# A change to a kernel

A Trainium2 kernel in raw Bass. Each change is traced through the code before it is run; then its result is given, and at the end why.

## The inputs

From the reference program:

~~~python
D_MODEL = 1024
BATCH = 1
SEQ = 128
DEPTH = 2
DEC_BATCH = 1
DEC_SEQ = 256
PAST_LEN = 128
GRID_W = 64
RW_HEADS = 4
RW_N = 64
RW_W = RW_HEADS * RW_N
RW_LORA_W = 64
RW_LORA_A = 64
RW_LORA_G = 128
RW_DIR = RW_LORA_W + RW_LORA_A + RW_LORA_G
RW_IN = 3 * RW_W + 2 * RW_DIR
RW_GN_EPS = 64e-5
GLA_HEADS = 4
GLA_DK = 32
GLA_DV = 64
GLA_QK = GLA_HEADS * GLA_DK
GLA_W = GLA_HEADS * GLA_DV
GLA_LORA = 16
GLA_DIR = GLA_LORA + GLA_W
GLA_IN = 2 * GLA_QK + GLA_W + 2 * GLA_DIR
GLA_TAU = 16.0
GLA_CHUNK = 64
DIFF_HEADS = 4
DIFF_D = 64
DIFF_W = DIFF_HEADS * 2 * DIFF_D
DIFF_IN = 3 * DIFF_W
Q_BLOCK = 128
ROPE_BASE = 10000.0
MIX_W = RW_W + GLA_W + DIFF_W
IN_W = RW_IN + GLA_IN + DIFF_IN
D_FF = 2816
N_MOD = 9
LN_EPS = 1e-5
NORM_EPS = 1e-6
ALPHA = (2 * DEPTH) ** 0.25
BETA = (8 * DEPTH) ** -0.25
F32 = jnp.float32
kernel_name = 'hybrid_rwkv7_gla_diffattn_dit_step'
~~~

The reference program's inputs, by name, type and shape:

~~~text
x_prompt: float32 [1, 128, 1024]
x_sample: float32 [1, 256, 1024]
state_rwkv: float32 [1, 2, 2, 4, 64, 64]
state_gla: float32 [1, 2, 2, 4, 32, 64]
cache_diff_k: float32 [1, 2, 128, 4, 128]
cache_diff_v: float32 [1, 2, 128, 4, 128]
c: float32 [1, 1024]
c_ctx: float32 [1024]
w_ada: float32 [2, 1024, 9216]
b_ada: float32 [2, 9216]
ln_g: float32 [2, 3, 1024]
ln_b: float32 [2, 3, 1024]
ffn_w_gate: float32 [2, 2, 1024, 2816]
ffn_w_up: float32 [2, 2, 1024, 2816]
ffn_w_down: float32 [2, 2, 2816, 1024]
w_in: float32 [2, 1024, 3872]
w_out: float32 [2, 1024, 1024]
rw_mu: float32 [2, 2, 1280]
rw_k_k: float32 [2, 256]
rw_k_a: float32 [2, 256]
rw_w0: float32 [2, 2, 256]
rw_w_up: float32 [2, 2, 64, 256]
rw_a0: float32 [2, 2, 256]
rw_a_up: float32 [2, 2, 64, 256]
rw_g_up: float32 [2, 2, 128, 256]
rw_r_k: float32 [2, 2, 4, 64]
rw_gn_g: float32 [2, 2, 256]
rw_gn_b: float32 [2, 2, 256]
gla_a_up: float32 [2, 2, 16, 128]
gla_a_b: float32 [2, 2, 128]
gla_gn_g: float32 [2, 64]
diff_lam: float32 [2, 4, 64]
diff_gn_g: float32 [2, 128]
~~~

## The kernel

This version passes the check below. Parts that the changes do not touch are left out, as marked.

~~~python
import math
from contextlib import ExitStack
import numpy as np
import concourse.bass as bass
from concourse import mybir
F32 = mybir.dt.float32
I32 = mybir.dt.int32
FR = mybir.dt.float32r
ALU = mybir.AluOpType
ACT = mybir.ActivationFunctionType
AX = mybir.AxisListType.X
P = 128
# ... lines 13 to 47 left out
CHW = 2048
RING = 6
N_ADA = 12
# ... lines 51 to 62 left out
N_CHUNKS = N_ADA + 2 * N_FFN + N_FEAT + N_TOKM + N_OUT
ADA_SLOTS = 2
HALVES = 2 * N_ADA
EARLY_HALVES = 4
def project_stream():
# ... lines 68 to 73 left out
    for c in range(N_TOKM):
        out.append(("tokm", c))
        if q < N_ADA:
# ... lines 77 to 168 left out
        self.eng, self.sem, self.n = eng, sem, 0
# ... lines 170 to 179 left out
        self.row, self.rounded_row, self.at, self.top = row, rounded_row, 0, 0
# ... lines 181 to 188 left out
def trunk_kernel(nc, x_in, c_in, consts, weights, w_ad, par_in, ln_in, row_in, bgate_in, rw_state_in, gla_state_in,
                 kc_in, vc_in, first_ada, ada_in, b_first, y_out, rw_out, gla_out, k_out, v_out, dumps=None):
    with ExitStack() as ctx:
# ... lines 192 to 194 left out
        def sem(name, lasting=False):
            s = ctx.enter_context(nc.semaphore(name))
            if not lasting:
                every.append(s)
            return s
# ... lines 200 to 248 left out
        put.at = h_mark
# ... lines 250 to 254 left out
        ada_ring = put(ADA_SLOTS * CHW).rearrange("p (s n) -> p s n", s=ADA_SLOTS)
        mod_row = put(3 * DM)
        cache_mark = put.at
        put.at = h_mark
        res_tmp = put(GROUPS * DM).rearrange("p (g n) -> p g n", g=GROUPS)
        put.at = ffn_mark
# ... lines 261 to 274 left out
        put.at = att_mark
# ... lines 276 to 280 left out
        put.at = cache_mark
        kc = put(HEADS * PAST).rearrange("p (h t) -> p h t", h=HEADS)
        vc = put(DIFF_W)
        put.at = diff_mark
# ... lines 285 to 290 left out
        put.at = diff_mark
# ... lines 292 to 303 left out
        put.at = 0
# ... lines 305 to 307 left out
        put.at = mixer_mark
# ... lines 309 to 321 left out
        put.at = 0
# ... lines 323 to 327 left out
        put.at = unit_mark
        m4 = put(3 * heads_all).rearrange("p (q g d h n) -> p q g d h n", q=3, g=GROUPS, d=2, h=HEADS)
        rsb = by_head()
        put.at = unit_mark
# ... lines 332 to 335 left out
        put.at = 0
        xz = put(2 * heads_all).rearrange("p (s g d h n) -> p s g d h n", s=2, g=GROUPS, d=2, h=HEADS)
        assert put.at <= ffn_mark
        put.at = 0
        mt = put(heads_all).rearrange("p (g c d i n) -> p g c d i n", g=GROUPS, c=2, d=2, i=2)
        kr_tok = by_head()
        put.at = ffn_mark + 2 * WPAD
        am = by_head()
        off = by_head()
        assert put.at <= ffn_mark + 10 * WPAD
        put.at = ffn_mark + 2 * WPAD
        be_tok = by_head()
        kh_tok = by_head()
        put.at = kr_mark
        qt = put(heads_all).rearrange("p (g c d i n) -> p g c d i n", g=GROUPS, c=2, d=2, i=2)
        assert put.at <= kr_mark + 4 * WPAD
        put.at = be_mark
        nu = by_head()
        nw = by_head()
        assert put.at <= unit_mark
        put.at = unit_mark + 3 * heads_all
        zz = put(heads_all).rearrange("p (g c d i n) -> p g c d i n", g=GROUPS, c=2, d=2, i=2)
        spare = lnrow[:, :, :].rearrange("p s n -> p (s n)")
        wsb = spare[:, 0:heads_all].rearrange("p (g n) -> p g n", g=GROUPS)
        state_in = spare[:, 0:2 * 4 * P].rearrange("p (d n m) -> p d n m", d=2, n=4)
        state_sum = spare[:, 1024:1024 + 4 * P].rearrange("p (s d m) -> p s d m", s=2, d=2)
        put.at = kr_mark
        mixT_lo = put.rounded(KT * TOK).rearrange("p (k t) -> p k t", k=KT)
        assert put.at <= be_mark
        put.at = be_mark
        out_w_hi.append(put.rounded(UNIT))
        ggate = put(1536).rearrange("p (d g n) -> p d g n", d=2, g=GROUPS)
        assert put.at <= unit_mark
        put.at = 0
        mixT = put(KT * TOK).rearrange("p (k t) -> p k t", k=KT)
        mixT_hi = put.rounded(KT * TOK).rearrange("p (k t) -> p k t", k=KT)
        assert put.at <= ffn_mark + 10 * WPAD
        proj_w_hi = lnrow_r[:, :, :]
        neg_lam = small[:, 0:1]
        lam4 = small[:, 1:5]
        c0 = small[:, 8:18]
        ka1 = small[:, 18:20]
        att_max = small[:, 20:24].rearrange("p (b c) -> p b c", b=2)
        att_r = small[:, 24:28].rearrange("p (b c) -> p b c", b=2)
        att_sum = small[:, 28:52].rearrange("p (u c) -> p u c", c=2)
        diff_ss = small[:, 52:64]
        gla_ss = small[:, 64:88]
        gn_mean = small[:, 88:112]
        gn_var = small[:, 112:136]
        bonus = small[:, 136:160]
        first_bias = small[:, 160:176]
        ln_mv = small[:, 177:183].rearrange("p (g n) -> p g n", g=GROUPS)
        ln_r = small[:, 183:192].rearrange("p (g n) -> p g n", g=GROUPS)
        diff_gn = lnrow[:, 1, 0:P]
        eps_col = small[:, 176:177]
        arrived = [sem(f"arrived{s}") for s in range(RING)]
        used = sem("used")
        x_loaded = sem("x_loaded", True)
        y_stored = sem("y_stored", True)
        c_loaded = sem("c_loaded", True)
        silu_ready = sem("silu_ready", True)
        first_bias_loaded = sem("first_bias_loaded", True)
        par_loaded = sem("par_loaded", True)
        lnrow_loaded = sem("lnrow_loaded", True)
        gate_bias_loaded = sem("gate_bias_loaded", True)
        rows_clear = sem("rows_clear")
        meeting = sem("meeting")
        mods_done = sem("mods_done")
        cond_sum = sem("cond_sum")
        cond_ready = sem("cond_ready")
        mod_row_mm = sem("mod_row_mm")
        mod_row_ready = sem("mod_row_ready")
        ada_arrived = [sem(f"ada_arrived{s}") for s in range(ADA_SLOTS)]
        gate_part = sem("gate_part")
        part_turned = sem("part_turned")
        gate_row_ready = sem("gate_row_ready")
        gate_wide = sem("gate_wide")
        gate_ready = sem("gate_ready")
        acc_done = sem("acc_done")
        acc_read = sem("acc_read")
        stats_ready = sem("stats_ready")
        std_ready = sem("std_ready")
        rstd_ready = sem("rstd_ready")
        normed = sem("normed")
        scaled = sem("scaled")
        x_ready = sem("x_ready")
        x_last_ready = sem("x_last_ready")
        turned = sem("turned")
        turn_even = sem("turn_even")
        turn_odd = sem("turn_odd")
        h_rounded = sem("h_rounded")
        h_ready = sem("h_ready")
        w_rounded = sem("w_rounded")
        w_ready = sem("w_ready")
        act_rounded = sem("act_rounded")
        act_split = sem("act_split")
        mix_rounded = sem("mix_rounded")
        mix_split = sem("mix_split")
        tokm_half = sem("tokm_half")
        out_mm = sem("out_mm")
        gate_mm = sem("gate_mm")
        up_mm = sem("up_mm")
        silu_done = sem("silu_done")
        act_ready = sem("act_ready")
        c0_ready = sem("c0_ready")
        feat_mm = sem("feat_mm")
        feat_out = sem("feat_out")
        tokm_mm = sem("tokm_mm")
        tokm_out = sem("tokm_out")
        stored = sem("stored")
        rope_mm = sem("rope_mm")
        rope_done = sem("rope_done")
        scores_mm = sem("scores_mm")
        max_ready = sem("max_ready")
        exp_done = sem("exp_done")
        weights_ready = sem("weights_ready")
        weights_turned = sem("weights_turned")
        weightsT_ready = sem("weightsT_ready")
        att_mm = sem("att_mm")
        att_out = sem("att_out")
        att_var = sem("att_var")
        att_std = sem("att_std")
        lam_dots = sem("lam_dots")
        lam_exp = sem("lam_exp")
        gla_log_mm = sem("gla_log_mm")
        gla_cleared = sem("gla_cleared")
        gla_log_read = sem("gla_log_read")
        gla_log_abs = sem("gla_log_abs")
        gla_b_ready = sem("gla_b_ready")
        gla_dist = sem("gla_dist")
        gla_exp = sem("gla_exp")
        gla_scaled = sem("gla_scaled")
        gla_att_mm = sem("gla_att_mm")
        gla_att_read = sem("gla_att_read")
        gla_last = sem("gla_last")
        gla_last_exp = sem("gla_last_exp")
        gla_keys = sem("gla_keys")
        gla_keys_mm = sem("gla_keys_mm")
        gla_keysT = sem("gla_keysT")
        gla_out_mm = sem("gla_out_mm")
        gla_out_read = sem("gla_out_read")
        gla_state_mm = sem("gla_state_mm")
# ... lines 478 to 579 left out
        def row_base(j):
            return (0, HALVES, HALVES + 8)[j]
        def products_base(j):
            return (0, HALVES, HALVES + N_ADA)[j]
# ... lines 584 to 600 left out
        def modulation_rows(pe):
# ... lines 602 to 605 left out
            for i in range(16):
                if i % 4 == 0:
                    pe.wait_ge(mod_row_ready, i // 4 + 1)
# ... lines 609 to 614 left out
        def modulation_copies(sc):
            for b in range(4):
                sc.wait_ge(mod_row_mm, b + 1)
                sc.activation(mod_row[:, b * 512:b * 512 + 512], ps[b][:, :], ACT.Copy).then_inc(mod_row_ready, 1)
# ... lines 619 to 631 left out
        def clear(sems):
            for q in sems:
                nc.gpsimd.sem_clear(q)
            nc.all_engine_barrier()
        with nc.Block() as block:
            @block.sync
            def _(sp):
                for n in range(N_ADA):
                    if n >= RING:
                        sp.wait_ge(used, n - RING + 1)
                    sp.dma_start(ring[:, n % RING, :], first_ada[n]).then_inc(arrived[n % RING], 16)
            @block.tensor
            def _(pe):
                pe.wait_ge(silu_ready, 1)
                modulation_rows(pe)
                gate_rows(pe)
            @block.scalar
            def _(sc):
                sc.wait_ge(rows_clear, 1)
                sc.dma_start(silu_c[:, 0:16].rearrange("p (k c) -> p k c", k=KT), c_in).then_inc(c_loaded, 16)
                sc.wait_ge(c_loaded, 16)
                sc.activation(silu_c[:, 0:16], silu_c[:, 0:16], ACT.Silu).then_inc(silu_ready, 1)
                sc.dma_start(const[:, :], consts).then_inc(x_loaded, 16)
                sc.dma_start(x[:, :, :], x_in).then_inc(x_loaded, 16)
                modulation_copies(sc)
            @block.vector
            def _(ve):
                ve.memset(eps_col[:, :], LN_EPS)
                ve.wait_ge(first_bias_loaded, 16)
                modulation_sums(ve, 1, ps[6][:, 0:32], first_bias)
                gate_sums(ve)
            @block.gpsimd
            def _(po):
                po.memset(silu_c[:, :], 0.0).then_inc(rows_clear, 1)
                po.memset(gate_row[:, :], 0.0).then_inc(rows_clear, 1)
                po.wait_ge(rows_clear, 2)
                po.dma_start(gate_row[0:2, :], bgate_in[0, :, 0, :]).then_inc(gate_bias_loaded, 16)
                po.dma_start(first_bias, b_first).then_inc(first_bias_loaded, 16)
        clear([*arrived, used, mod_row_mm, mod_row_ready, mods_done, cond_sum, cond_ready, gate_row_ready, rows_clear])
        def layer(l, last):
            with nc.Block() as block:
                @block.sync
                def _(sp):
                    chunks = N_CHUNKS
                    rounds = chunks // RING
                    def load(n, slot):
                        sp.dma_start(ring[:, slot, :], weights[l, n]).then_inc(arrived[slot], 16)
                    for s in range(RING):
                        load(s, s)
                    with sp.Fori(1, rounds) as r:
                        for s in range(RING):
                            sp.wait_ge(used, r * RING + (s - RING + 1))
                            load(r * RING + s, s)
                    for n in range(rounds * RING, chunks):
                        sp.wait_ge(used, n - RING + 1)
                        load(n, n % RING)
                    if last:
                        for g in range(GROUPS):
                            if g < 2:
                                sp.wait_ge(x_ready, 2 * (NMIX - 1) + g + 1)
                            else:
                                sp.wait_ge(x_last_ready, NMIX)
                            sp.dma_start(y_out[:, g, :], x[:, g, :]).then_inc(y_stored, 16)
                        sp.wait_ge(y_stored, 16 * GROUPS)
                @block.tensor
                def _(pe):
                    def half_row(j, i, bank, lo):
                        n = N_ADA * (j // 2) + i // 2
                        if i % 2 == 0:
                            pe.wait_ge(ada_arrived[n % ADA_SLOTS], 16 * (n // ADA_SLOTS + 1))
                        w = ada_ring[:, n % ADA_SLOTS, :].rearrange("p (k n) -> p k n", k=KT)
                        for k in ROW_ORDER:
                            rows_at = slice(32 * (k // 2), 32 * (k // 2) + 32)
                            mm = pe.matmul(bank[rows_at, lo:lo + P], silu_c[:, 2 * (k % 2):2 * (k % 2) + 32],
                                           w[:, k, P * (i % 2):P * (i % 2) + P], start=(k % 2 == 0), stop=(k % 2 == 1),
                                           skip_group_check=True)
                        mm.then_inc(mod_row_mm, 1)
                    def turn_row(part, to, i):
                        return pe.matmul(to[:, 2 * i:2 * i + 2], part, sel[:, :, 0], start=True, stop=True,
                                         skip_group_check=True)
                    def spread_gate(j):
                        if j > 0:
                            pe.wait_ge(gate_row_ready, j)
                        pe.wait_ge(turn_even, 4 * j + 4)
                        for c in range(2):
                            for n in range(2):
                                pe.matmul(ps[4 + 2 * c + n][:, :], sel[:, c, :], gate_row[:, n * 512:n * 512 + 512],
                                          start=True, stop=True).then_inc(gate_wide, 1)
                    def turn_x(j):
                        for k in range(KT):
                            bank = ps[7] if k % 2 == 0 else ps[1]
                            if k >= 2:
                                pe.wait_ge(turn_even if k % 2 == 0 else turn_odd, 4 * j + k // 2)
                            for g in range(GROUPS):
                                if k == 0 and j > 0:
                                    if g < 2:
                                        pe.wait_ge(x_ready, 2 * (j - 1) + g + 1)
                                    else:
                                        pe.wait_ge(x_last_ready, j)
                                mm = pe.transpose(bank[:, g * P:g * P + P], x[:, g, k * P:k * P + P], ident)
                            mm.then_inc(turned, 1)
                    def three(out, ws, hs, start, stop, first_inc=None):
                        (w_h, w_l), (h_h, h_l) = ws, hs
                        mm = pe.matmul(out, w_h, h_h, start=start, stop=False, skip_group_check=True)
                        if first_inc is not None:
                            mm.then_inc(first_inc, 1)
                        pe.matmul(out, w_h, h_l, start=False, stop=False, skip_group_check=True)
                        return pe.matmul(out, w_l, h_h, start=False, stop=stop, skip_group_check=True)
                    def feed_forward(j, rides):
                        name = f"ffn{j}"
                        i0, rows0 = FT * (j // 2), row_base(j)
                        def unit(u):
                            pe.wait_ge(w_ready, UNITS[name] + u + 1)
                            return w_hi[:, u % HI_FFN, :], low_unit(name, u), used if u % 2 == 0 and u > 0 else None
                        def widen(bank, u, done, fresh=False):
                            hi, lo, free = unit(u)
                            for k in range(KT):
                                if fresh:
                                    pe.wait_ge(h_ready, KT * j + k + 1)
                                c = slice(k * P, k * P + P)
                                mm = three(bank[:, 0:TOK], (hi[:, c], lo[:, c]), (h_hi[:, k, :], h_lo[:, k, :]), k == 0,
                                           k == KT - 1, free if k == 0 else None)
                            mm.then_inc(done, 1)
                        def tile_up(f):
                            u = 0 if f == 0 else 3 * f - 1
                            if i0 + f > 0:
                                pe.wait_ge(silu_done, i0 + f)
                            if rides and f >= 2:
                                pe.wait_ge(mod_row_ready, rows0 + f + EARLY_HALVES - 2)
                                half_row(j, f + EARLY_HALVES - 2, ps[0], TOK)
                            widen(ps[0], u, gate_mm, fresh=(f == 0))
                            if rides and f == 1:
                                for i in range(EARLY_HALVES):
                                    half_row(j, i, ps[2 + i // 2], P * (i % 2))
                            if i0 + f > 0:
                                pe.wait_ge(act_ready, i0 + f)
                            if rides and f >= 2:
                                if f == 2:
                                    for i in range(EARLY_HALVES):
# ... lines 771 to 777 left out
                        def tile_down(f):
# ... lines 779 to 781 left out
                            if rides and first:
                                pe.wait_ge(mod_row_ready, rows0 + EARLY_HALVES)
# ... lines 784 to 806 left out
                    def project():
                        def row_part(q):
# ... lines 809 to 813 left out
                            if q in (2, 3, 4, 5, 6, 7):
                                pe.wait_ge(mod_row_ready, rows0 + q - 1)
                            elif q == 8:
                                pe.wait_ge(mod_row_ready, rows0 + 7)
# ... lines 818 to 828 left out
                        def turn_part(q):
                            pe.wait_ge(mod_row_ready, rows0 + q + 1)
# ... lines 831 to 836 left out
                        rows0 = row_base(1)
# ... lines 838 to 1255 left out
                        pe.wait_ge(z_out, 6)
                        pe.wait_ge(inner_out, 3)
                        pe.wait_ge(state_ready, 10)
                        outer((7, 5), 1)
                        outer((4, 0), 2)
                    def rwkv_gates():
                        for d in range(2):
                            for g in range(GROUPS):
                                t = slice(pcol(g), pcol(g) + P)
                                pe.matmul(ps[1 + 3 * d + g][:, 0:256], psh[:, d, t], g_up[:, d, :], start=True,
                                          stop=True).then_inc(gates_mm, 1)
                    def mix_out():
                        def turn(n):
                            k = OUT_ORDER[n]
                            if n >= 2:
                                pe.wait_ge(mix_read, n - 1)
                            elif n == 1:
                                pe.wait_ge(gates_out, 1)
                            for g in range(GROUPS):
                                mm = pe.transpose(ps[n % 2][:, g * P:g * P + P], mixed[:, g, k * P:k * P + P], ident)
                            mm.then_inc(mix_turned, 1)
                        for n in range(6):
                            turn(n)
                        for n in range(KT):
                            k = OUT_ORDER[n]
                            if n == 5:
                                pe.wait_ge(heads_out, 1)
                                turn(6)
                                turn(7)
                            pe.wait_ge(w_ready, UNITS["out"] + n + 1)
                            pe.wait_ge(mix_split, n + 1)
                            hi, lo = out_w_hi[n % HI_OUT], low_unit("out", n)
                            for g in range(GROUPS):
                                t = slice(g * P, g * P + P)
                                for h in range(2):
                                    c = slice(h * 512, h * 512 + 512)
                                    mm = three(ps[2 + 2 * g + h][:, :], (mixT_hi[:, k, t], mixT_lo[:, k, t]),
                                               (hi[:, c], lo[:, c]), n == 0, n == KT - 1,
                                               used if n % 2 == 0 and n > 0 and g == 0 and h == 0 else None)
                            if n < KT - 1:
                                mm.then_inc(out_mm, 1)
                        mm.then_inc(acc_done, 1)
                        pe.drain().then_inc(used, 1)
                    meet = Meeting(pe)
                    turn_x(0)
                    feed_forward(0, True)
                    pe.wait_ge(par_loaded, 16 * LAYER_DMAS * l + 16 * LAYER_DMAS)
                    turn_x(1)
                    project()
                    meet()
                    attention()
                    meet()
                    gla()
                    rwkv()
                    meet()
                    rwkv_units()
                    meet()
                    rwkv_gates()
                    mix_out()
                    turn_x(2)
                    feed_forward(2, not last)
                @block.scalar
                def _(sc):
                    own = Line(sc, line_s)
                    def round_unit(stretch, u, place):
                        n = PLACE[stretch, u // 2]
# ... lines 1322 to 1330 stand in the diff
                                sc.wait_ge(gate_wide, 4 * j + 2 * c + n + 1)
                                sc.activation(gate[:, c, n * 512:n * 512 + 512], ps[4 + 2 * c + n][:, :], ACT.Copy,
                                              scale=1.0 if j == 1 else 0.5).then_inc(gate_ready, 1)
                    def turn_x(j):
                        full = mix_h_full if j == 1 else h_full
                        if j > 0:
                            sc.wait_ge(cond_ready, j)
                        if j == 2:
                            for u in range(2):
                                round_unit(f"ffn{j}", u, w_hi[:, u, :])
                        for k in range(1, KT, 2):
                            sc.wait_ge(turned, KT * j + k + 1)
                            sc.activation(full[:, k, 0:P], ps[1][:, 0:P], ACT.Identity, bias=cond[:, k, 0:1],
                                          scale=cond[:, 8 + k, 0:1])
                            sc.activation(full[:, k, P:TOK], ps[1][:, P:TOK], ACT.Identity, bias=cond[:, k, 1:2],
                                          scale=cond[:, 8 + k, 1:2]).then_inc(turn_odd, 1)
                        if j == 0:
                            for u in range(2):
                                round_unit(f"ffn{j}", u, w_hi[:, u, :])
                        for k in range(KT):
                            if k % 2 == 0:
                                sc.wait_ge(turn_even, 4 * j + k // 2 + 1)
                            else:
                                sc.wait_ge(turn_odd, 4 * j + k // 2 + 1)
                            sc.activation(h_hi[:, k, :], full[:, k, :], ACT.Copy).then_inc(h_rounded, 1)
                    def feed_forward(j, rides):
                        name = f"ffn{j}"
                        i0 = FT * (j // 2)
                        def silu(f):
                            sc.wait_ge(gate_mm, i0 + f + 1)
                            if i0 + f > 0:
                                sc.wait_ge(act_ready, i0 + f)
                            sc.activation(sgt[:, f % 2, :], ps[0][:, 0:TOK], ACT.Silu).then_inc(silu_done, 1)
# ... lines 1364 to 1374 stand in the diff
                        gates(j)
                        for f in range(1, FT):
                            silu(f)
                            if rides:
                                if f == 1:
                                    sc.wait_ge(mod_row_mm, products_base(j) + EARLY_HALVES)
                                    for i in range(EARLY_HALVES):
                                        keep_row(i, ps[2 + i // 2], P * (i % 2))
                                else:
                                    keep_row(f + EARLY_HALVES - 2, ps[0], TOK)
                            for u in range(3 * f + 2, 3 * f + (5 if f < FT - 1 else 3)):
                                round_unit(name, u, w_hi[:, u % HI_FFN, :])
                    def norm(j):
                        def root(g):
                            sc.wait_ge(stats_ready, GROUPS * j + g + 1)
                            sc.activation(ln_r[:, g, 0:1], ln_mv[:, g, 1:2], ACT.Sqrt,
                                          bias=eps_col[:, 0:1]).then_inc(std_ready, 1)
                        def normalise(g):
                            sc.wait_ge(rstd_ready, GROUPS * j + g + 1)
                            sc.activation(x[:, g, :], x[:, g, :], ACT.Identity, bias=ln_r[:, g, 2:3],
                                          scale=ln_r[:, g, 1:2]).then_inc(normed, 1)
                        root(0)
                        root(1)
                        normalise(0)
                        root(2)
                        normalise(1)
                        normalise(2)
                    def project():
                        def round_feat(f):
                            if f >= HI_PROJ:
                                sc.wait_ge(feat_mm, f - HI_PROJ + 2)
                            round_unit("feat", f, proj_w_hi[:, f % HI_PROJ, :])
                        def round_tokm(m):
                            if m < HI_PROJ:
                                sc.wait_ge(feat_mm, 2 * N_FEAT - HI_PROJ + m + 2)
                            else:
                                q, part, end = tokm_place(m - HI_PROJ)
                                if end:
                                    sc.wait_ge(tokm_mm, GROUPS * q + GROUPS)
                                else:
                                    sc.wait_ge(tokm_half, m - HI_PROJ - q + 1)
                            round_unit("tokm", m, proj_w_hi[:, m % HI_PROJ, :])
                        round_feat(0)
                        round_feat(1)
                        sc.wait_ge(feat_mm, 1)
                        sc.activation(adT[0:64, :], ps[0][0:64, 0:TOK], ACT.Copy).then_inc(feat_out, 1)
                        gates(1)
                        def keep_part(q):
                            sc.wait_ge(mod_row_mm, products_base(1) + q + 1)
                            if q >= 2:
                                sc.wait_ge(part_turned, q - 1)
                            sc.activation(mod_part[:, q % 2, :], ps[4 + 2 * (q % 2)][:, 0:256],
                                          ACT.Copy).then_inc(mod_row_ready, 1)
                        for i in range(2 * N_FEAT):
                            sc.wait_ge(feat_mm, i + 2)
                            if i + 2 < 2 * N_FEAT:
                                round_feat(i + 2)
                            else:
                                round_tokm(i + 2 - 2 * N_FEAT)
                            bank = ps[(i + 1) % 4]
                            if i < 10:
                                sc.activation(praw[:, i, 1:1 + P], bank[:, 0:P], ACT.Copy)
                                out = praw[:, i, pcol(1):pcol(1) + LAT]
                                src, scale = bank[:, P:TOK], 1.0
                            elif i < 12:
                                out, src, scale = (qg, bank[:, 0:TOK], GLA_DK ** -0.5) if i == 10 else (kg, bank[:, 0:TOK], 1.0)
# ... lines 1441 to 1652 left out
                def _(ve):
# ... lines 1654 to 1678 left out
                    def feed_forward(j, rides):
                        name = f"ffn{j}"
                        i0, rows0 = FT * (j // 2), row_base(j)
                        def product(f):
# ... lines 1683 to 1685 left out
                            if rides and f == 16:
# ... lines 1687 to 1700 left out
                        if rides:
                            ve.wait_ge(mod_row_ready, rows0 + HALVES)
# ... lines 1703 to 2077 left out
                        own.link(ve.tensor_reduce(gn_mean, y, AX, ALU.add))
                        own.link(ve.tensor_scalar(gn_mean, gn_mean, 1.0 / 64, None, ALU.mult))
                        own.link(ve.tensor_tensor(y, y, gn_mean.unsqueeze(2).to_broadcast(heads), ALU.subtract))
                        own.link(ve.tensor_tensor(t, y, y, ALU.mult))
                        own.link(ve.tensor_reduce(gn_var, t, AX, ALU.add))
                        ve.tensor_scalar(gn_var, gn_var, 1.0 / 64, RW_GN_EPS, ALU.mult, ALU.add).then_inc(rw_var, 1)
                        weight(0)
                        low(0)
                        low(1)
                        weight(1)
                        for n in range(2, 6):
                            low(n)
                        for d in range(2):
                            own.step(ve.tensor_tensor(
                                gtmp2[:, d, :, :].rearrange("p g (h n) -> p (g h) n", h=HEADS),
                                vt[:, :, :].rearrange("p g (h n) -> p (g h) n", h=HEADS),
                                bonus[:, 12 * d:12 * d + 12].unsqueeze(2).to_broadcast([P, 12, 64]), ALU.mult))
                        ve.wait_ge(rw_std, 1)
                        own.link(ve.reciprocal(gn_var, gn_var))
                        own.link(ve.tensor_tensor(y, y, gn_var.unsqueeze(2).to_broadcast(heads), ALU.mult))
                        weight(2)
                        for d in range(2):
                            wide = [P, GROUPS, 256]
                            gain = row("gn_g")[:, 256 * d:256 * d + 256].unsqueeze(1).to_broadcast(wide)
                            shift = row("gn_b")[:, 256 * d:256 * d + 256].unsqueeze(1).to_broadcast(wide)
                            own.link(ve.tensor_tensor(yall[:, d, :, :], yall[:, d, :, :], gain, ALU.mult))
                            own.link(ve.tensor_tensor(yall[:, d, :, :], yall[:, d, :, :], shift, ALU.add))
                        weight(3)
                        own.link(ve.tensor_tensor(yall[:, :, :, :], yall[:, :, :, :], gtmp2[:, :, :, :], ALU.add))
                        ve.wait_ge(gates_out, 1)
                        own.link(ve.tensor_tensor(yall[:, :, :, :], yall[:, :, :, :], ggate[:, :, :, :], ALU.mult))
                        weight(4)
                        ve.tensor_tensor(mixed[:, :, 0:256], yall[:, 0, :, :], yall[:, 1, :, :],
                                         ALU.add).then_inc(heads_out, 1)
                        weight(5)
                        for n in range(6, KT):
                            low(n)
                            weight(n)
                    meet = Meeting(ve)
                    turn_x(0)
                    ve.wait_ge(par_loaded, 16 * LAYER_DMAS * l + 16 * LAYER_DMAS)
                    feed_forward(0, True)
                    norm(0)
                    turn_x(1)
                    project()
                    meet()
                    attention()
                    meet()
                    gla()
                    rwkv()
                    meet()
                    rwkv_units()
                    meet()
                    mix_out()
                    norm(1)
                    turn_x(2)
                    feed_forward(2, not last)
                    norm(2)
                @block.gpsimd
                def _(po):
                    def norm(j):
                        for g in range(2):
                            po.wait_ge(scaled, GROUPS * j + g + 1)
                            po.tensor_tensor(x[:, g, :], x[:, g, :], lnrow[:, 1, :], ALU.add).then_inc(x_ready, 1)
                        if j == 1:
# ... lines 2143 to 2148 stand in the diff
                        po.wait_ge(rows_clear, j + 1)
                        bias = bgate_in[l, :, j + 1, :] if j < NMIX - 1 else bgate_in[l + 1, :, 0, :]
                        po.dma_start(gate_row[0:2, :], bias).then_inc(gate_bias_loaded, 16)
                    def rwkv():
                        po.memset(st[:, :, 0, :], 0.0)
                        for d in range(2):
                            po.wait_ge(rates_ready, d + 1)
                            po.wait_ge(kk_ready, 1)
                            po.tensor_tensor(be[:, d, :, WIN], sa[:, :, WIN], kk[:, :, WIN], ALU.mult).then_inc(rate_kk, 1)
                            po.wait_ge(keys_ready, d + 1)
                            if d == 1:
                                po.wait_ge(bonus_mm, 1)
                            po.tensor_tensor(rkd[:, :, WIN], psh[:, 2:4, WIN], kn[:, :, WIN], ALU.mult).then_inc(bonus_in, 1)
                    def rwkv_units():
                        wide = [P, 2, HEADS, CHUNK]
                        for v in range(1, RW_LEVELS):
                            for g in range(GROUPS):
                                if v == 1:
                                    po.wait_ge(xz_first, g + 1)
                                    for s in range(2):
                                        half = xz[:, s, g, :, :, :].rearrange("p d h n -> p (d h) n")
                                        po.tensor_tensor(half, half, ident64.unsqueeze(1).to_broadcast([P, 2 * HEADS, CHUNK]),
                                                         ALU.add).then_inc(xz_ready, 1)
                                else:
                                    po.wait_ge(lx_mm, GROUPS * (v - 2) + g + 1)
                                po.tensor_tensor(off[:, g, :, :, :], am[:, g, :, :, :],
                                                 rw_halves[:, :, v - 1, :].unsqueeze(2).to_broadcast(wide),
                                                 ALU.mult).then_inc(off_ready, 1)
                    po.dma_start(par[:, :], par_in[l]).then_inc(par_loaded, 16)
                    po.dma_start(wad[:, :, :], w_ad[l]).then_inc(par_loaded, 16)
                    po.dma_start(rows[:, :], row_in[l].partition_broadcast(P)).then_inc(par_loaded, 16)
                    po.dma_start(kc, kc_in[l]).then_inc(par_loaded, 16)
# ... lines 2181 to 2187 stand in the diff
                    meet()
                    po.memset(g_att[:, :, :, :], 0.0).then_inc(gla_cleared, 1)
                    po.dma_start(g_st[:, :, 1, :], gla_state_in[l]).then_inc(gla_loaded, 16)
                    po.wait_ge(gla_out_read, 2 * GROUPS)
                    po.dma_start(st[:, :, 1, :], rw_state_in[l]).then_inc(rw_loaded, 16)
                    rwkv()
                    meet()
                    rwkv_units()
                    meet()
# ... lines 2197 to 2203 stand in the diff
        with nc.Fori(0, DEPTH - 1) as l:
            layer(l, False)
        layer(DEPTH - 1, True)
def kernel(**inputs):
    import concourse.bacc as _bacc
    from concourse.bass_utils import run_bass_kernel_spmd as _run
    a = {k: np.asarray(v) for k, v in inputs.items()}
    L = DEPTH
    def cols(w):
        n = w.shape[2] // 256
        return w.reshape(L, KT, P, n, 256).transpose(0, 3, 2, 1, 4).reshape(L, n, P, CHW)
    def ffn(f):
        g, u = (a[w][:, f].reshape(L, KT, P, FT, P).transpose(0, 3, 2, 1, 4).reshape(L, FT, P, UNIT)
                for w in ("ffn_w_gate", "ffn_w_up"))
        d = a["ffn_w_down"][:, f].reshape(L, FT, P, UNIT)
        order = [g[:, 0], u[:, 0]]
        for t in range(1, FT):
            order += [g[:, t], u[:, t], d[:, t - 1]]
        order.append(d[:, FT - 1])
        return np.stack([np.concatenate(order[i:i + 2], 2) for i in range(0, FFN_UNITS, 2)], 1)
    def tiles_(w):
        n = w.shape[2] // 256
        return w.reshape(L, KT, P, n, 2, P).transpose(0, 3, 2, 4, 1, 5).reshape(L, n, P, CHW)
    def rows_(w):
        n = w.shape[1] // 256
        return w.reshape(L, n, 2, P, DM).transpose(0, 1, 3, 2, 4).reshape(L, n, P, CHW)
    ada = cols(a["w_ada"]).reshape(L, NMIX, N_ADA, P, CHW)
    w_in = a["w_in"]
    gl, df = RW_IN, RW_IN + GLA_IN
    feat = tiles_(np.concatenate([w_in[:, :, 0:RW_IN + 2 * GLA_QK], w_in[:, :, df:df + 2 * DIFF_W]], 2))
    g0 = gl + 2 * GLA_QK + GLA_W
    half = GLA_LORA + GLA_W
    wide = np.stack([w_in[:, :, df + 2 * DIFF_W:],
                     np.concatenate([w_in[:, :, g0 + GLA_LORA:g0 + half],
                                     w_in[:, :, g0 + half + GLA_LORA:g0 + 2 * half]], 2)], 1)
    wide = wide.reshape(L, 2, 2, KT // 2, P, 512).transpose(0, 1, 2, 4, 3, 5).reshape(L, 4, P, CHW)
    tokm = np.concatenate([wide, cols(w_in[:, :, gl + 2 * GLA_QK:g0])], 1)
    w_out = rows_(a["w_out"].reshape(L, KT, P, DM)[:, list(OUT_ORDER)].reshape(L, DM, DM))
    mixing = {"feat": feat, "tokm": tokm, "ada2": ada[:, 2]}
    mixing = np.stack([mixing[name][:, c] for name, c in STREAM], 1)
    weights = np.concatenate([ffn(0), mixing, w_out, ffn(1)], 1)
    rides = np.stack([ada[:, 1], np.roll(ada[:, 0], -1, axis=0)], 1)
    assert weights.shape[1] == N_CHUNKS
    weights = np.ascontiguousarray(weights)
    ad = np.zeros((L, DM, 64), np.float32)
    for d in range(2):
        ad[:, :, 32 * d:32 * d + GLA_LORA] = w_in[:, :, g0 + d * half:g0 + d * half + GLA_LORA]
    ad = ad.reshape(L, KT, P, 64).transpose(0, 2, 1, 3)
    par = np.zeros((L, P, N_PAR), np.float32)
    def tiles(v, n):
        return np.moveaxis(v.reshape(L, -1, P), 2, 1)
    up = par[:, :, PAR["rw_up"]].reshape(L, P, 2, 256)
    up[:, 0:64] = a["rw_w_up"].transpose(0, 2, 1, 3)
    up[:, 64:128] = a["rw_a_up"].transpose(0, 2, 1, 3)
    par[:, :, PAR["rw_up"]] = up.reshape(L, P, 512)
    par[:, :, PAR["g_up"]] = a["rw_g_up"].transpose(0, 2, 1, 3).reshape(L, P, 512)
    for d in range(2):
        par[:, 32 * d:32 * d + GLA_LORA, PAR["gla_up"]] = a["gla_a_up"][:, d]
    b_ada = a["b_ada"].reshape(L, NMIX, 3, DM)
    later = np.concatenate([b_ada[:, 1:, 0:2], np.roll(b_ada[:, 0:1, 0:2], -1, axis=0)], 1)
    par[:, :, PAR["b_mod"]] = tiles(later, 8)
    par[:, :, PAR["mu"]] = tiles(a["rw_mu"], 10)
    par[:, :, PAR["k_k"]] = tiles(a["rw_k_k"], 2)
    par[:, :, PAR["k_a"]] = tiles(a["rw_k_a"], 2)
    par[:, :, PAR["w0"]] = tiles(a["rw_w0"], 2)
    par[:, :, PAR["a0"]] = tiles(a["rw_a0"], 2)
# ... lines 2270 to 2291 left out
    ins = {"x_in": xx, "c_in": cc, "consts": shape_constants(), "weights": weights, "w_ad": ad, "par_in": par,
           "ln_in": ln, "row_in": row, "bgate_in": bg, "rw_state": rw0.reshape(L, P, 2, P),
           "gla_state": gl0.reshape(L, P, 2, 256), "kc_in": kc, "vc_in": vc,
           "first_ada": ada[0, 0], "ada_in": rides, "b_first": tiles(b_ada[:, 0, 0:2], 8)[0]}
# ... lines 2296 to 2312 left out
~~~

## The check

Each version is built for the chip and then run in the instruction-level simulator with its race detector on. The run must end, and the outputs must be finite and agree with the reference within bounds. A version can fail by a data race, a semaphore race, a deadlock, NaN or inf, wrong values, a read of memory that it has not written, or a refusal by the build. The simulator fills memory that was never written with NaN and refuses most reads of bytes that still belong to an earlier tile.

## Change 1, to the kernel above

~~~diff
--- before.py
+++ after.py
@@ -1322,9 +1322,6 @@
                         if u % 2 == 0:
                             sc.wait_ge(arrived[n % RING], 16 * (n // RING + 1))
                         sc.activation(place, unit_of(stretch, u), ACT.Copy).then_inc(w_rounded, 1)
-                    def load_rows(j, n):
-                        slot = n % ADA_SLOTS
-                        sc.dma_start(ada_ring[:, slot, :], ada_in[l, j // 2, n]).then_inc(ada_arrived[slot], 16)
                     def gates(j):
                         for c in range(2):
                             for n in range(2):
@@ -1364,11 +1361,6 @@
                         def keep_row(i, bank, lo):
                             sc.wait_ge(mod_row_mm, products_base(j) + i + 1)
                             sc.activation(mod_row[:, i * P:i * P + P], bank[:, lo:lo + P], ACT.Copy).then_inc(mod_row_ready, 1)
-                            if i % 2 == 1 and i // 2 + ADA_SLOTS < N_ADA:
-                                load_rows(j, i // 2 + ADA_SLOTS)
-                        if rides:
-                            for n in range(ADA_SLOTS):
-                                load_rows(j, n)
                         for u in range(2, 5):
                             round_unit(name, u, w_hi[:, u, :])
                         silu(0)
@@ -2143,6 +2135,14 @@
                             po.wait_ge(x_ready, 2 * (j + 1))
                             po.wait_ge(x_last_ready, j + 1)
                             po.dma_start(lnrow[:, :, :], ln_in[l, j + 1].partition_broadcast(P)).then_inc(lnrow_loaded, 16)
+                    def load_rows(j):
+                        for n in range(N_ADA):
+                            slot = n % ADA_SLOTS
+                            if n == ADA_SLOTS:
+                                next_gate(j)
+                            if n >= ADA_SLOTS:
+                                po.wait_ge(mod_row_ready, row_base(j) + 2 * (n - ADA_SLOTS) + 2)
+                            po.dma_start(ada_ring[:, slot, :], ada_in[l, j // 2, n]).then_inc(ada_arrived[slot], 16)
                     def next_gate(j):
                         po.wait_ge(gate_wide, 4 * j + 4)
                         po.memset(gate_row[:, :], 0.0).then_inc(rows_clear, 1)
@@ -2181,7 +2181,7 @@
                     po.dma_start(vc, vc_in[l]).then_inc(par_loaded, 16)
                     po.dma_start(lnrow[:, :, :], ln_in[l, 0].partition_broadcast(P)).then_inc(lnrow_loaded, 16)
                     meet = Meeting(po)
-                    next_gate(0)
+                    load_rows(0)
                     norm(0)
                     next_gate(1)
                     meet()
@@ -2197,7 +2197,7 @@
                     po.dma_start(lnrow[:, :, :], ln_in[l, 1].partition_broadcast(P)).then_inc(lnrow_loaded, 16)
                     norm(1)
                     if not last:
-                        next_gate(2)
+                        load_rows(2)
                     norm(2)
             if not last:
                 clear(every)
~~~

### Trace

1. The hunks, in order.
- Hunk 1 removes ScalarE's `load_rows(j, n)`, the DMA of `ada_in[l, j // 2, n]` into `ada_ring[:, slot, :]` with `ada_arrived[slot]` +16.
- Hunk 2 removes its calls: the two first loads at the head of ScalarE's `feed_forward`, and the refill after each odd `keep_row`.
- Hunk 3 adds GpSimd's `load_rows(j)`: 12 DMAs, `next_gate(j)` at n = 2, a wait on `mod_row_ready` for n ≥ 2.
- Hunk 4 replaces `next_gate(0)` by `load_rows(0)`.
- Hunk 5 replaces `next_gate(2)` by `load_rows(2)` under `if not last`.

2. Legality. A plain fp32 DMA from DRAM to SBUF issued from GpSimd: the Trainium skill, "DMA: Bandwidth & Descriptors", lists direct DMAs on the software path from that engine. No PSUM operand, no transpose, no new space. The index `l` already appears in `par_in[l]` on this queue.

3. Refill counts for j = 0. `row_base(0)` = 0, so n = 2 waits for `mod_row_ready` ≥ 2, n = 7 for 12, n = 11 for 20. `half_row(j, i)` reads chunk i // 2 from slot (i // 2) % 2. Value 2(n−2)+2 is reached by `keep_row(2(n−2)+1)`, which sits behind `sc.wait_ge(mod_row_mm, products_base(j) + i + 1)`, so both halves of chunk n−2 have been multiplied. The refill of a slot is ordered after its readers, as the removed call was.

4. Refill counts for j = 2. `row_base(2)` = HALVES + 8 = 32, while `products_base(2)` = 36. The two count different semaphores: TensorE itself waits `mod_row_ready, rows0 + f + EARLY_HALVES - 2` with `rows0 = row_base(j)`, so 32 is the right base. n = 2 waits for 34, n = 11 for 52. TensorE expects `ada_arrived` at 16·(n // 2 + 1) with n = 12 + i // 2: 112 for the first chunk, after six loads per slot from j = 0. The counts agree, and each slot has one DMA in flight.

5. Does `next_gate(j)` at n = 2 close a cycle? It waits `gate_wide, 4 * j + 4`. ScalarE's `gates(j)` waits for the same four increments and stands before `for f in range(1, FT)`, hence before every `keep_row`. In the passing code the load of chunk 2 therefore also came after `gate_wide` = 4j+4. Chunks 0 and 1 are issued before `next_gate`, and the early halves i = 0..3 need only those. No new cycle arises there.

6. `norm(0)` on GpSimd now follows `load_rows(0)`, whose last wait is `mod_row_ready` ≥ 20, reached inside `feed_forward(0)`. VectorE's `norm(0)` comes after its own `feed_forward`, which waits for `rows0 + HALVES` = 24, so nothing blocks. The bias DMA into `gate_row` is still issued at the same point relative to `gate_wide`.

7. The waits that vanish with hunk 2: the first two loads had no wait of their own, but sat on ScalarE's queue after `turn_x(j)`, behind `sc.wait_ge(cond_ready, j)`, `turned`, `turn_even` and `turn_odd`. On GpSimd n = 0 and 1 have no wait at all. What else lives in the bytes of `ada_ring`?

8. Layout. `put.at = h_mark`, some left-out buffers, then `ada_ring = put(ADA_SLOTS * CHW)` (4096 words), `mod_row = put(3 * DM)`, `cache_mark = put.at`. So `kc` and `vc` start above both and do not overlap the ring. `res_tmp` starts again at `h_mark` with GROUPS·DM = 3·1024 = 3072 words. Lines 250 to 254, which fix the offset of `ada_ring` above `h_mark`, are left out. The printed code shows `h_hi[:, k, :]` and `h_full` of KT·TOK = 8·384 = 3072 words each; one such buffer between `h_mark` and the ring keeps `res_tmp` clear of it. Overlap with `res_tmp` is not shown.

9. j = 0. The two loads follow the parameter DMAs at the start of the layer block. Earlier users of those bytes belong to the previous block, closed by `clear(...)` with `nc.all_engine_barrier()`. TensorE had consumed every earlier chunk through `ada_arrived`. Within the block the ring has its own place in the feed-forward layout, and `turn_x(0)` writes `h_full` and `h_hi`, which coexist with it. This side is closed by the barrier.

10. j = 2. The mixer layouts reuse the row from `put.at = 0`, `ffn_mark`, `kr_mark`, `be_mark` and `unit_mark`, so the ring's bytes carry mixer buffers. Candidates live in `mix_out`: `mixT`, `mixT_hi`, `mixT_lo`, `out_w_hi`, `ggate`, `yall`, `gtmp2`, `mixed`. What orders `load_rows(2)` after them? It follows `norm(1)` on GpSimd, which executes `po.wait_ge(scaled, GROUPS * j + g + 1)` for g = 0, 1, values 4 and 5, and then, for `j == 1`, `po.wait_ge(x_ready, 2 * (j + 1))` = 4 and `po.wait_ge(x_last_ready, j + 1)` = 2.

11. What those values imply. `x_last_ready` = 2 is the wait TensorE uses before transposing `x[:, 2, :]` in `turn_x(2)`, so it marks the final x of group 2 after norm 1; `x_ready` = 4 marks groups 0 and 1. Final x depends on the output projection through `mm.then_inc(acc_done, 1)` on the last matmul of `mix_out`. The Trainium skill, "TensorE: Matmul & The Clock Gate", states that matmuls finish in program order, so all reads of `mixT_hi`, `mixT_lo` and `out_w_hi` are done. Those matmuls waited on `mix_split`, `w_ready` and `heads_out`, which cover the writers and the readers of `yall`, `ggate` and `mixed`. Any use of `res_tmp` in norm 1 feeds the same final x. VectorE's `norm` body is left out.

12. Remaining window for j = 2: the loads may now overlap `turn_x(2)`, where they formerly followed it. That stage reads `x`, `cond`, `ps[1]`, `ps[7]` and writes `h_full`, `h_hi`, `h_lo`, `w_hi`, all feed-forward buffers alive together with the ring. `mix_h_full` is used only when `j == 1`. `mod_part`, behind `cond_ready` = 2, was copied in `project`, several `meet()` barriers earlier. No shared bytes appear.

13. j = 1 and the last layer. `load_rows(0)` ends within `feed_forward(0)`, and TensorE waits for chunks 10 and 11 through `ada_arrived` before `turn_x(1)`, so no load spills into the mixer. With `last`, `load_rows(2)` is skipped and `feed_forward(2, not last)` does not ride; `next_gate(2)` was skipped there before too. For the looped layer, all 24 loads land before `clear(every)`, since TensorE waits for 192 on each slot.

14. Semaphore hazards. `ada_arrived[slot]` is incremented only from GpSimd now, starts at 0, and within one `load_rows` the next increment on a slot follows TensorE's passing of the previous wait through `mod_row_mm` and `mod_row_ready`. `mod_row_ready` has ScalarE as its single incrementer in the layer, so each new wait is met by one sequence.

15. Weighing. Counts, cycles and refill ordering all close. The riskiest new access is the pair of unwaited loads n = 0, 1 of `load_rows(2)` into bytes shared with mixer buffers; `po.wait_ge(x_last_ready, j + 1)` with `po.wait_ge(x_ready, 2 * (j + 1))` in `norm(1)` closes it. The residual risk is a data race through the left-out layout. The version is expected to pass.

Verdict before the run: it passes the check (chance of passing: 80 in 100).

### Result

The version failed with a semaphore race.

~~~text
SemaphoreRace: Pool (I-19588) drains, which waits for semaphore $122 ada_arrived0 to reach 288, the software DGE's count for the DMAs it queued on it, but the semaphore is at 96 after being decremented or cleared without a dma_reset: on hardware Pool is still waiting (dma_reset the semaphore before clearing it).
~~~

## Trying a fix

The message says that Pool's drain waits for `ada_arrived0` to reach 288, the software DGE's running count, while the semaphore holds 96. Layer 0 queues 12 loads on slot 0, six in each `load_rows`, so 192. `clear(every)` then zeroes the semaphore, but not that count. Layer 1 skips `load_rows(2)` and adds six loads, so 96 against 192 + 96 = 288. The change set this off by moving the `sc.dma_start` to `po.dma_start`, while `ada_arrived` stayed in `every`. `ada_arrived1` has the same fault. A repair can keep both out of the clear and let TensorE's waits count on across layers, as `par_loaded` does with its multiple of `l`. No call of `dma_reset` is printed, whereas lasting semaphores are already used for Pool's other loads.

~~~diff
--- before.py
+++ after.py
@@ -406,5 +406,5 @@
         mod_row_mm = sem("mod_row_mm")
         mod_row_ready = sem("mod_row_ready")
-        ada_arrived = [sem(f"ada_arrived{s}") for s in range(ADA_SLOTS)]
+        ada_arrived = [sem(f"ada_arrived{s}", True) for s in range(ADA_SLOTS)]
         gate_part = sem("gate_part")
         part_turned = sem("part_turned")
@@ -699,5 +699,6 @@
                         n = N_ADA * (j // 2) + i // 2
                         if i % 2 == 0:
-                            pe.wait_ge(ada_arrived[n % ADA_SLOTS], 16 * (n // ADA_SLOTS + 1))
+                            pe.wait_ge(ada_arrived[n % ADA_SLOTS],
+                                       16 * (2 * N_ADA // ADA_SLOTS) * l + 16 * (n // ADA_SLOTS + 1))
                         w = ada_ring[:, n % ADA_SLOTS, :].rearrange("p (k n) -> p k n", k=KT)
                         for k in ROW_ORDER:
~~~

Both slots now keep their counts: 192 after layer 0, and 288 after the last layer, which is what the drain expects. TensorE's offset is 192·l, so layer 1 waits for 208 to 288. The message came after the six loads of layer 1, so the earlier overlaps had already been run. The risks left are the new wait values on TensorE and a left-out wait on these semaphores. Both look small. Chance of passing: 90 in 100.

The patched version passed the check.

The run confirms that the lasting semaphores and the offset in `l` close the reported fault; the patched version was not run on a chip. The patch cures the fault: value and count now agree. It adds no wait and keeps the loads on GpSimd, giving up only the per-layer clear of these two semaphores. The two edits were not tested apart. Whether the left-out lines hold another wait on these semaphores is not shown; none caused a failure.

## Why change 1 failed

The deciding rule comes from the message: Pool's drain waits for the software DGE's running count of the DMAs it queued on a semaphore, and a clear without `dma_reset` leaves that count standing. The same clear stood in the original kernel, but there ScalarE issued these loads through the hardware DGE, so Pool held no count for them. That Pool would still be waiting on hardware is the message's statement; no chip was run.

The trace in hindsight. Step 14 stopped short: "`ada_arrived[slot]` is incremented only from GpSimd now, starts at 0". That holds for the semaphore's value, but not for the software DGE's count when the last layer starts. The step checked increments against waits and in effect assumed that `sem_clear` fully resets a semaphore whichever engine issues the DMAs. Step 13 reached the place, "all 24 loads land before `clear(every)`"; that is true, but it settles the timing of the clear, not whether the clear is allowed. Step 2 noted the move to the software path and asked about legality without asking about the completion semaphore.

The printed declarations showed the contrast: `first_bias_loaded`, `par_loaded`, `lnrow_loaded` and `gate_bias_loaded`, all incremented by `po.dma_start`, carry `True`, and `ada_arrived` did not. Step 15's "Counts, cycles and refill ordering all close" was false for the count that Pool's drain waits for, and the residual risk it named, a data race, was the wrong one. No data race was reported; the patched version keeps the same unwaited loads and passes, which settles nothing about the chip.

To carry over. When a DMA moves from the ScalarE or Sync queue to GpSimd, check whether its completion semaphore is cleared or decremented anywhere while Pool still keeps a count for it, inside a loop or outside. By this run's message, such a semaphore needs a `dma_reset` before the clear; the patched version instead leaves it uncleared and offsets the waits per layer.
